# A change to a kernel

A Trainium2 kernel in raw Bass. Each change is traced through the code before it is run; then its result is given, and at the end why.

## The inputs

From the reference program:

~~~python
D_MODEL = 2048
BATCH = 1
SEQ = 512
DEPTH = 1
DEC_BATCH = 8
DEC_SEQ = 8
PAST_LEN = 4096
PAGE_SIZE = 128
HEAD_DIM = 128
N_Q_HEADS = 8
N_KV_HEADS = 2
ATTN_W = N_Q_HEADS * HEAD_DIM
KV_W = N_KV_HEADS * HEAD_DIM
LRU_W = D_MODEL // 2
N_LRU_BLOCKS = 8
LRU_BLOCK = LRU_W // N_LRU_BLOCKS
CONV_W = 4
LRU_C = 8.0
MIX_W = ATTN_W + LRU_W
IN_W = ATTN_W + 2 * KV_W + 2 * LRU_W
D_FF = 4 * D_MODEL
WINDOW = 128
ATTN_BLOCK = WINDOW
N_BUCKETS = 32
MAX_DISTANCE = 128
N_META = 16
EPS = 1e-6
kernel_name = "hymba_griffin_swa_sink_hybrid_step"
_drawn_inputs = setup_inputs
def setup_inputs(seed: int = 0) -> dict:
    key = jax.random.key(seed)
    ks = jax.random.split(key, 32)
    f32 = jnp.float32
    def nrm(k, shape, scale):
        return jax.random.normal(k, shape, f32) * scale
    kv_buf = min(WINDOW, PAST_LEN)
    u = jax.random.uniform(ks[15], (DEPTH, LRU_W), f32, 0.9, 0.999)
    a0 = u ** (1.0 / LRU_C)
    lru_lambda = jnp.log(a0) - jnp.log1p(-a0)
    return {
        "x_prompt": nrm(ks[0], (BATCH, SEQ, D_MODEL), 1.0),
        "x_sample": nrm(ks[1], (DEC_BATCH, DEC_SEQ, D_MODEL), 1.0),
        "cache_k_win": nrm(ks[2], (DEPTH, DEC_BATCH, kv_buf, N_KV_HEADS, HEAD_DIM), 1.0),
        "cache_v_win": nrm(ks[3], (DEPTH, DEC_BATCH, kv_buf, N_KV_HEADS, HEAD_DIM), 1.0),
        "state_conv": nrm(ks[4], (DEPTH, DEC_BATCH, CONV_W - 1, LRU_W), 1.0),
        "state_lru": nrm(ks[5], (DEPTH, DEC_BATCH, LRU_W), 0.5),
        "meta_tokens": nrm(ks[6], (N_META, D_MODEL), 1.0),
        "norm_mix_g": 1.0 + nrm(ks[7], (DEPTH, D_MODEL), 0.02),
        "w_in": nrm(ks[8], (DEPTH, D_MODEL, IN_W), D_MODEL ** -0.5),
        "conv_w": nrm(ks[9], (DEPTH, CONV_W, LRU_W), CONV_W ** -0.5),
        "conv_b": nrm(ks[10], (DEPTH, LRU_W), 0.01),
        "w_gate_a": nrm(ks[11], (DEPTH, N_LRU_BLOCKS, LRU_BLOCK, LRU_BLOCK), LRU_BLOCK ** -0.5),
        "b_gate_a": nrm(ks[12], (DEPTH, LRU_W), 0.01),
        "w_gate_x": nrm(ks[13], (DEPTH, N_LRU_BLOCKS, LRU_BLOCK, LRU_BLOCK), LRU_BLOCK ** -0.5),
        "b_gate_x": nrm(ks[14], (DEPTH, LRU_W), 0.01),
        "lru_lambda": lru_lambda,
        "attn_sinks": nrm(ks[16], (DEPTH, N_Q_HEADS), 1.0),
        "rel_bias": nrm(ks[17], (N_BUCKETS, N_Q_HEADS), 0.5),
        "attn_out_g": 1.0 + nrm(ks[18], (DEPTH, ATTN_W), 0.02),
        "rec_out_g": 1.0 + nrm(ks[19], (DEPTH, LRU_W), 0.02),
        "w_out": nrm(ks[20], (DEPTH, MIX_W, D_MODEL), MIX_W ** -0.5),
        "norm_mlp_g": 1.0 + nrm(ks[21], (DEPTH, D_MODEL), 0.02),
        "w_up": nrm(ks[22], (DEPTH, D_MODEL, D_FF), D_MODEL ** -0.5),
        "w_down": nrm(ks[23], (DEPTH, D_FF, D_MODEL), D_FF ** -0.5),
        "final_norm_g": 1.0 + nrm(ks[24], (D_MODEL,), 0.02),
    }
def setup_inputs(seed=0):
    import zlib
    import numpy as np
    out = dict(_drawn_inputs(seed))
    spreads = {}
    factors = {'b_gate_a': 24.069,
     'b_gate_x': 8.0,
     'attn_sinks': 8.0,
     'attn_out_g': 72.186,
     'rec_out_g': 68.452,
     'norm_mlp_g': 13.315,
     'final_norm_g': 22.616}
    for name, (base, spread) in spreads.items():
        noise = np.random.default_rng([zlib.crc32(name.encode()), seed]).standard_normal(out[name].shape)
        drawn = base * np.exp(spread * noise) if base else spread * noise
        out[name] = __import__('jax').numpy.asarray(drawn.astype(out[name].dtype))
    for name, factor in factors.items():
        out[name] = (out[name] * factor).astype(out[name].dtype)
    return out
~~~

## The kernel

This version passes the check below. Parts that the changes do not touch are left out, as marked.

~~~python
from contextlib import ExitStack
import numpy as np
import concourse.bass as bass
from concourse import mybir
F32 = mybir.dt.float32
F32R = mybir.dt.float32r
ALU = mybir.AluOpType
ACT = mybir.ActivationFunctionType
AX = mybir.AxisListType
P = 128
D_MODEL = 2048
SEQ = 512
# ... lines 13 to 70 left out
UP = D_FF // (2 * P)
DEPTH = KT // 2
DOWN = UP + DEPTH - 1
TILES2 = UP + DOWN
QSLOTS = DEPTH + 1
HW = HA
CW = 4 * HW
def window(v):
    if v < UP:
        return list(range(DEPTH))
    t = v - UP
    return list(range(max(0, t - DEPTH + 1), min(t + 1, UP)))
UP_SLOT = [8, 0, 1, 5, 2, 3, 4, 6]
EARLY = 4
TURN = 4
HEADS_REC = (4, 6)
def quad_at(v, j):
    return UP_SLOT[j] if v < UP else (DEPTH - 1 + j) % QSLOTS
def quad_number(v, j):
    return j if v < UP else DEPTH + j
SUMMED = range(1, DEPTH + 1)
def diffs_before(n):
    return 3 * (n - sum(DEPTH + j < n for j in SUMMED))
FIN_BANKS = [(3, 1), (7, 5)]
X_OPERAND = [0, 1, 2, 5, 4, 3, 6]
SEEDED = [1, 2, 5, 6]
W_FREED = [5, 6, 7, 3]
# ... lines 98 to 104 stand in the diff
PD = [sum(4 if _w in PLAIN else 7 for _w in range(_v)) for _v in range(TILES2 + 1)]
STRASSEN = [sum(_w not in PLAIN for _w in range(_v)) for _v in range(TILES2 + 1)]
X3_SLOT = 4
def before(v):
    return max(w for w in range(v) if w not in PLAIN)
def plain_bank(v):
    return 4 * ((v - UP + 1) % 2)
AHEAD = 4
SPARE = (5, 7)
HOMES = 11
HOME = []
for _v in range(TILES2):
    _t = _v - UP
    if 1 <= _t <= 3:
        HOME.append(1 + _t)
    elif _t > UP:
        HOME.append(5 + _t - UP - 1)
    else:
        HOME.append(_v % 2)
def stores_before(v):
    return sum(HOME[w] == HOME[v] for w in range(min(v, 2 * UP - 1)) if not UP <= w < FIRST_SEEDED)
def added_before(v):
    return sum(HOME[w] == HOME[v] for w in range(UP, min(v, FIRST_SEEDED)))
def loads_upto(v):
    return sum(HOME[w] == HOME[v] for w in range(FIRST_SEEDED, v + 1))
def norm_blocks(cols):
    c0, width = cols
# ... lines 132 to 148 left out
def hymba_layer(nc, weights, x_t, params, consts, rel_bias, onehot, gy_mask, w_gates, cache_kt, cache_v,
# ... lines 150 to 152 left out
    hid_dram = nc.dram_tensor("hid_dram", [UP, P, CW], F32, kind="Internal").ap()
    hid_s = nc.dram_tensor("hid_s", [len(SUMMED), P, CW], F32, kind="Internal").ap()
    h_dram = nc.dram_tensor("h_dram", [DEPTH, P, CW], F32, kind="Internal").ap()
# ... lines 156 to 162 left out
    def sb(name, shape, dt, offset):
        return nc.alloc_sbuf_tensor_at(name, [P] + shape, dt, offset=offset)
    def small(name, shape, dt=F32):
        return sb(name, shape, dt, region(4 * int(np.prod(shape))))
    QUAD = 2 * 7 * HW * 4
    CB = CW * 4
    quads_at = region(QSLOTS * QUAD)
# ... lines 170 to 172 left out
    t2_at = region(SLAB * 4)
    pairs_at = region(3 * 2 * SLAB * 4)
    reg_a = quads_at
    reg_low = reg_a + 2 * KT * TILE
    reg_x = quads_at + 5 * QUAD
    reg_h = quads_at + (QSLOTS - 1) * QUAD
    xact = sb("xact", [2, 2, KT // 2, T], F32R, reg_a)
    def act_tile(lo, k):
        return xact[:, k // 8, lo, k % 8, :]
    ring_at = blocks_at + 3 * SLAB * 4
    w_raw = sb("w_raw", [RAW, SLAB], F32, ring_at)
    ring_at += RAW * SLAB * 4
    w_hi = [sb(f"w_hi{i}", [SLAB_K, P], F32R, ring_at + SLAB * 4 * o) for i, o in enumerate((2, 1, 5, 6))]
    w_lo = [sb(f"w_lo{i}", [SLAB_K, P], F32R, ring_at + SLAB * 4 * o) for i, o in enumerate((3, 4, 0, 7))]
    par = small("par", [NPAR])
    con = small("con", [2, P])
    rb = small("rb", [T])
    nrm = small("nrm", [4, 5])
    nrm_b = small("nrm_b", [4, 6])
    lut = small("lut", [1])
    assert top[0] <= nc.sbuf_usable_end, top[0] - nc.sbuf_usable_end
    quad = sb("quad", [QSLOTS, 2, 7, HW], F32R, quads_at)
    stage = sb("stage", [2, 4, HW], F32, stage_at)
    quad_in = sb("quad_in", [2, 4, HW], F32, stage_at + CB)
    diff = sb("diff", [4, HW], F32, stage_at + 3 * CB)
    diff_b = sb("diff_b", [4, HW], F32, quads_at + 5 * QUAD)
    late = sb("late", [2, 6, HW], F32, stage_at + CB)
# ... lines 200 to 206 stand in the diff
    fin_b = sb("fin_b", [3, 4, HW], F32, quads_at + 4 * QUAD)
    fin_sq = sb("fin_sq", [4, HW], F32, stage_at + 2 * CB)
    fin_acc = sb("fin_acc", [4, HW], F32, stage_at + 3 * CB)
    fin_diag = sb("fin_diag", [2, HW], F32, quads_at + 5 * QUAD)
    fin_sum = sb("fin_sum", [2, HW], F32, quads_at + 5 * QUAD + 4 * HW * 4)
    fin_last = sb("fin_last", [4, HW], F32, quads_at + 5 * QUAD + 6 * HW * 4)
    fin_rb = sb("fin_rb", [2, HW], F32, quads_at + 5 * QUAD + 2 * HW * 4)
    def home(v):
        b = HOME[v]
        if b < 2:
            return stage[:, b, :, :]
        if b < 5:
            return ramp[:, b - 2, :, :]
        return fin[:, b - 5, :, :] if b < 8 else fin_b[:, b - 8, :, :]
    top[0] = reg_low
    gate_w = small("gate_w", [2, P])
    conv_out = small("conv_out", [NB, 9, HIST])
    lru_out = small("lru_out", [NB, 1 + DEC_B])
    stat = small("stat", [3, 6, GQ])
    mlp_b = small("mlp_b", [T])
    assert top[0] <= reg_x
    top[0] = reg_x + KT * TILE
    acc = small("acc", [T])
    sq = small("sq", [2, T])
    sp2 = small("sp2", [NB])
    spt = small("spt", [4, NB])
    half_b = small("half_b", [2, NB])
# ... lines 234 to 351 left out
    prod_done = sem("prod_done")
    evac = sem("evac")
    s1_ready = sem("s1_ready")
    p4_ready = sem("p4_ready")
    x3_landed = sem("x3_landed")
    x3_hi = sem("x3_hi")
    x3_lo = sem("x3_lo")
    plain_copied = sem("plain_copied")
# ... lines 360 to 412 left out
    def w_operand(v, i):
        if v in PLAIN:
# ... lines 415 to 417 left out
    def w_half(v, i, lo):
        return w_pair[:, (PD[v] + i) % 3, lo, 0:len(window(v)), :]
# ... lines 420 to 452 left out
    def _(sp):
# ... lines 454 to 481 left out
        def w_load(v, b):
# ... lines 483 to 485 left out
            if g >= 6:
                vo, bo = divmod(g - 6, 4)
                sp.wait_ge(wl_ready, PD[vo] + (bo + 1 if vo in PLAIN else W_FREED[bo]))
            elif g == 3:
                sp.wait_ge(hi_ready, SLABS)
                sp.wait_ge(lo_ready, SLABS)
            elif g == 5:
# ... lines 493 to 498 left out
        def store_hid(v):
            sp.wait_ge(hid_squared, v + 1)
            sp.dma_start(hid_dram[v], home_flat(v)).then_inc(home_stored[HOME[v]], 16)
        def store_sum(v):
            sp.wait_ge(evac, EV[v + 1])
# ... lines 504 to 517 left out
        def upper_load(j):
# ... lines 519 to 521 left out
            sp.dma_start(quad_src(n)[:, 0:3, :].rearrange("p b n -> p (b n)"), hid_dram[j, :, 0:3 * HW]).then_inc(hid_landed, 16)
        def sums_load(j):
            k = SUMMED.index(j)
            sp.wait_ge(s_stored, 16 * (k + 1))
            sp.dma_start(diff_buf(DEPTH + j).rearrange("p b n -> p (b n)"), hid_s[k]).then_inc(s_landed[j % 2], 16)
        def hid_load(j):
            n = DEPTH + j
            sp.wait_ge(quad_lo, n)
            if j == 0:
                sp.wait_ge(diff_lo, DEPTH)
            if j - 1 not in SUMMED:
                sp.wait_ge(diff_ready, diffs_before(n))
            sp.wait_ge(home_stored[HOME[j]], 16 * (stores_before(j) + 1))
            if j not in SUMMED:
                sp.dma_start(quad_src(n).rearrange("p b n -> p (b n)"), hid_dram[j]).then_inc(hid_landed, 16)
                return
            sp.dma_start(quad_src(n)[:, 0:3, :].rearrange("p b n -> p (b n)"), hid_dram[j, :, 0:3 * HW]).then_inc(hid_landed, 16)
            if j != 2:
                sp.wait_ge(diff_lo, n if j in (1, 8) else n - 1)
            k = SUMMED.index(j)
            sp.wait_ge(s_stored, 16 * (k + 1))
            sp.dma_start(diff_buf(n).rearrange("p b n -> p (b n)"), hid_s[k]).then_inc(s_landed[j % 2], 16)
        for b in range(4):
            w_load(0, b)
        w_load(1, 0)
        w_load(1, 1)
        for v in range(TILES2):
            if v == UP:
                for b in (2, 3):
                    w_load(v + 1, b)
                for b in (0, 1):
                    w_load(v + 2, b)
                sp.wait_ge(prod_done, PD[UP])
                sums_load(2)
                continue
            if v == 2 * UP - 1:
                sp.wait_ge(prod_done, PD[v])
                for t in (1, 2, 3):
                    base_load(2 * UP + t)
            if v == 2 * UP:
                sp.wait_ge(prod_done, PD[v])
                for t in (4, 5, 6):
                    base_load(2 * UP + t)
            if FIRST_SEEDED < v <= 2 * UP - 1:
                store_sum(v - 1)
            if v < UP:
                w_load(v + 1, 2)
                if v >= 1:
                    store_hid(v - 1)
            if FIRST_SEEDED - 1 <= v < 2 * UP and HOME[v + 1] < 2:
                base_load(v + 1)
            if v > UP:
# ... lines 574 to 580 stand in the diff
            if v == UP - 14:
                hid_load(0)
            if v == UP - 8:
                hid_load(1)
            if UP + 1 < v < 2 * UP - 2:
                hid_load(v - UP + 2)
            w_load(v + 2, 0)
            w_load(v + 2, 1)
            if v == UP + 1:
                hid_load(3)
            if v == UP + 1:
                store_hid(UP - 1)
            if v - 1 in SUMMED:
                k = SUMMED.index(v - 1)
                sp.wait_ge(s_summed, 3 * k + 3)
                sp.dma_start(hid_s[k], diff[:, :, :].rearrange("p b n -> p (b n)")).then_inc(s_stored, 16)
        def y_store(half, f):
            b = 2 * half
            sp.dma_start(y_t[(f - 1) % DEPTH, :, b:b + 2, :], home(2 * UP - 1 + f)[:, b:b + 2, :]).then_inc(stored, 16)
        for half, f in ((1, 3), (1, 4), (1, 5), (1, 0), (1, 6), (1, 7), (1, 1), (0, 3), (0, 4), (1, 2), (0, 5), (0, 0),
                        (0, 6), (0, 1), (0, 7), (0, 2)):
            if f < 3:
                sp.wait_ge(y_pool_ready, (1 - half) * 3 + f + 1)
            else:
                sp.wait_ge(y_ready, (1 - half) * 5 + f - 2)
            y_store(half, f)
        sp.wait_ge(h_stored, 48 * DEPTH)
# ... lines 608 to 613 left out
    def _(pe):
# ... lines 615 to 824 left out
        pe.wait_ge(o_added, NU)
        token_sums(acc, bank=4)
        pe.wait_ge(pt_copied, NU)
        slab(S_OUT + 2, 2, 0, 0, True, True, att_ready_k)
        pe.wait_ge(h_half, 2)
        slab(S_OUT + 3, 3, 1, 0, True, True, late_spread)
        pe.wait_ge(group_out, G_OUT + 1)
        with pe.Fori(1, KT // 2 - TURN // 2) as j:
            for b in range(4):
                if b % 2:
                    pe.wait_ge(group_out, j * 2 + (G_OUT + b // 2))
                else:
                    pe.wait_ge(h_half, j * 2 + b // 2)
                slab(j * 4 + S_OUT + b, b, b % 2, 8 - 8 * (b % 2), True, True)
        for i in range(SLABS_OUT - 2 * TURN, SLABS_OUT):
            m = i - (SLABS_OUT - 2 * TURN) + KT - TURN
            if m == KT - TURN:
                pe.wait_ge(h_half, m)
            elif m < KT + 2:
                pe.wait_ge(group_out, G_OUT + m - 1)
            else:
                pe.wait_ge(h_ready, m - 5)
            slab(S_OUT + i, i % RING, i % 2, 0 if i < SLABS_OUT - TURN else 8, True, True,
                 head=HEADS_REC if i == SLABS_OUT - 1 else ())
        def bank_free(v, i):
            if v == 0:
                if i < 4:
# ... lines 852 to 861 stand in the diff
                pe.wait_ge(p4_ready, STRASSEN[v])
            else:
                at = {1: 1, 3: 2, 4: 4, 5: 5, 6: EVACS[v - 1]}[i]
                pe.wait_ge(evac, EV[v - 1] + at)
        def product(v, i, quads, opens, closes):
            wh, wl = w_half(v, i, 0), w_half(v, i, 1)
            sow = not (v >= FIRST_SEEDED and i in SEEDED)
            for j in quads:
                k, slot = j - window(v)[0], quad_at(v, j)
                for step, (w, lo) in enumerate(((wh, 0), (wh, 1), (wl, 0))):
                    ins = nc.tensor.matmul(ps[:, i, 0:HW], w[:, k, :], quad[:, slot, lo, X_OPERAND[i], :],
                                           start=sow and opens and j == quads[0] and step == 0,
                                           stop=closes and j == quads[-1] and step == 2, skip_group_check=not sow)
            if closes:
                ins.then_inc(prod_done, 1)
        def first_unit():
            early, late_q = list(range(EARLY)), list(range(EARLY, DEPTH))
            for i0, landed in ((0, quad_lo), (3, diff_lo)):
                trio = range(i0, i0 + 3)
                for i in trio:
                    bank_free(0, i)
                    pe.wait_ge(wl_ready, i + 1)
                    if i == i0:
                        pe.wait_ge(landed, EARLY)
                    product(0, i, early, True, False)
                for j in late_q[:-2]:
                    pe.wait_ge(landed, j + 1)
                    for i in trio:
                        product(0, i, [j], False, False)
                pe.wait_ge(landed, DEPTH - 1)
                product(0, i0, late_q[-2:-1], False, False)
                pe.wait_ge(landed, DEPTH)
                product(0, i0, late_q[-1:], False, True)
                for i in trio[1:]:
                    product(0, i, late_q[-2:], False, True)
            pe.wait_ge(h_added, KT)
            token_sums(acc)
            bank_free(0, 6)
            pe.wait_ge(wl_ready, 7)
            product(0, 6, window(0), True, True)
        def plain_free(v, f):
            if v == UP:
                pe.wait_ge(evac, EV[UP - 1] + (5 if f == 0 else 7))
            elif v == UP + 1 and f == 0:
                pe.wait_ge(s1_ready, UP)
                pe.wait_ge(evac, EV[UP - 1] + 1)
            elif v == UP + 1:
# ... lines 909 to 915 stand in the diff
        def plain_unit(v):
            quads = window(v)
            for i, (k, f) in enumerate(((0, 0), (0, 1), (1, 1), (1, 0))):
                if k == 0:
                    plain_free(v, f)
                pe.wait_ge(wl_ready, PD[v] + i + 1)
                if i == 0:
                    pe.wait_ge(quad_lo, quad_number(v, quads[-1]) + 1)
                    if v == UP:
                        pe.wait_ge(x3_lo, 1)
                wh, wl = w_half(v, i, 0), w_half(v, i, 1)
                for j in quads:
                    for h in range(2):
                        for step, (w, lo) in enumerate(((wh, 0), (wh, 1), (wl, 0))):
                            if k == 0 and h == 1:
                                x = quad[:, X3_SLOT, lo, j, :]
                            else:
                                x = quad[:, quad_at(v, j), lo, k + k * h, :]
                            ins = nc.tensor.matmul(ps[:, plain_bank(v) + 2 * f + h, 0:HW], w[:, j - quads[0], :], x,
                                                   start=k == 0 and j == quads[0] and step == 0,
                                                   stop=k == 1 and j == quads[-1] and step == 2)
                ins.then_inc(prod_done, 1)
        def unit(v):
            if v == 0:
                first_unit()
                return
            if v in PLAIN:
                plain_unit(v)
                return
            quads = window(v)
            newest = quad_number(v, quads[-1])
            for i in range(7):
                bank_free(v, i)
                pe.wait_ge(wl_ready, PD[v] + i + 1)
                if i == 0:
                    pe.wait_ge(quad_lo, newest + 1)
                if i == 3:
                    pe.wait_ge(diff_lo, newest + 1)
                product(v, i, quads, True, True)
                if v == 1 and i == 0:
# ... lines 956 to 984 left out
    def _(act):
        def w_high(s, slot, free=True):
# ... lines 987 to 989 left out
            nc.scalar.activation(w_hi[slot][:, :, :], w_raw[:, slot % RAW, :].rearrange("p (k n) -> p k n", k=SLAB_K),
                                 ACT.Copy).then_inc(hi_ready, 1)
# ... lines 992 to 997 left out
        def x_high(k):
            nc.scalar.activation(act_tile(0, k)[:, :], x_raw[:, k, :], ACT.Copy, scale=col("g_mix", k))\
# ... lines 1000 to 1028 left out
        def gate_high(n):
            act.wait_ge(gate_landed, (n + 1) * 16)
            nc.scalar.activation(gate_hi[:, :, :], gate_w[:, :, :], ACT.Copy).then_inc(gate_hi_ready, 1)
        def conv_high(n):
            act.wait_ge(conv_ready, n + 1)
            nc.scalar.activation(xc_hi[:, :], xc[:, :], ACT.Copy).then_inc(xc_hi_ready, 1)
# ... lines 1035 to 1110 left out
        nc.scalar.activation(v_tok[:, 1:5, :, :].rearrange("p b g d -> p (b g d)").rearrange("p (c n) -> p c n", c=2),
                             ps[:, 4:6, :], ACT.Copy).then_inc(v_copied, 1)
        nc.scalar.activation(v_tok[0:META, 0, :, :], ps[0:META, 6, 0:KV * P].rearrange("p (g d) -> p g d", g=KV),
                             ACT.Copy).then_inc(v_copied, 1)
        nc.scalar.activation(v_tok[0:TS, 5, :, :], ps[0:TS, 7, 0:KV * P].rearrange("p (g d) -> p g d", g=KV),
                             ACT.Copy).then_inc(v_copied, 1)
# ... lines 1117 to 1138 left out
        def pt_copy(u):
# ... lines 1140 to 1143 left out
            if kind == "prompt" and i > 0:
                nc.scalar.activation(probs_t[:, :, :, :], ps[:, 0:2, :].rearrange("p c (h n) -> p c h n", h=GQ),
                                     ACT.Copy).then_inc(pt_copied, 1)
            elif kind == "prompt":
                nc.scalar.activation(probs_t[0:META, 0, :, :], ps[0:META, 0, :].rearrange("p (h n) -> p h n", h=GQ),
                                     ACT.Copy).then_inc(act_step, 1)
                nc.scalar.activation(probs_t[:, 1, :, :], ps[:, 1, :].rearrange("p (h n) -> p h n", h=GQ),
                                     ACT.Copy).then_inc(pt_copied, 1)
            else:
                nc.scalar.activation(probs_t[:, 0, 0, :], ps[:, 0, 0:P], ACT.Copy).then_inc(act_step, 1)
                nc.scalar.activation(probs_t[0:TS, 1, 0, :], ps[0:TS, 1, 0:P], ACT.Copy).then_inc(pt_copied, 1)
        def out(u):
            kind, i, g = UNITS[u]
            act.wait_ge(o_ready, u + 1)
            if kind == "prompt":
                nc.scalar.activation(q[:, g * GQ:(g + 1) * GQ, META + i * P:META + (i + 1) * P],
                              ps[:, 2 + u % 2, 0:GQ * P].rearrange("p (h n) -> p h n", h=GQ), ACT.Copy).then_inc(o_copied, 1)
            else:
                c0 = TP + 32 * i
                nc.scalar.activation(q[:, g * GQ:(g + 1) * GQ, c0:c0 + 32].rearrange("p h (b t) -> p b h t", b=4),
                              ps[:, 2 + u % 2, 0:P].rearrange("p (b h t) -> p b h t", b=4, h=GQ), ACT.Copy).then_inc(o_copied, 1)
# ... lines 1165 to 1173 left out
        for u in range(NU + 1):
            if 2 <= u < NU:
                exps(u)
            if u < NB:
                nc.scalar.activation(act_tile(0, 8 + u)[:, META:T], rec[:, u, META:T], ACT.Copy).then_inc(xhi_ready, 1)
# ... lines 1179 to 1193 left out
        for k in range(HEADS):
            nc.scalar.activation(act_tile(0, k)[:, META:T], q[:, k, META:T], ACT.Copy, scale=col("g_att", k)).then_inc(xhi_ready, 1)
# ... lines 1196 to 1203 left out
        def store_h(j):
# ... lines 1205 to 1208 left out
            act.dma_start(at[:, 3 * HW:CW], part[:, 3, :]).then_inc(h_stored, 16)
        def gain_h(n):
# ... lines 1211 to 1213 left out
            nc.scalar.activation(quad_src(n)[:, 0:4:3, :], halves(h_tile(2 * n)), ACT.Copy,
                                 scale=col("g_mlp", 2 * n)).then_inc(u_ready, 1)
            nc.scalar.activation(quad_src(n)[:, 1:3, :], halves(h_tile(2 * n + 1)), ACT.Copy,
                                 scale=col("g_mlp", 2 * n + 1)).then_inc(u_ready, 1)
        def gain_late(n):
# ... lines 1219 to 1221 left out
            elif n == 6:
# ... lines 1223 to 1227 left out
            nc.scalar.activation(dst[0], halves(h_tile(2 * n)), ACT.Copy, scale=col("g_mlp", 2 * n)).then_inc(u_ready, 1)
            nc.scalar.activation(dst[1], halves(h_tile(2 * n + 1)), ACT.Copy, scale=col("g_mlp", 2 * n + 1)).then_inc(u_ready, 1)
        def quad_high(n):
# ... lines 1231 to 1237 left out
            elif n < DEPTH:
# ... lines 1239 to 1248 left out
            else:
# ... lines 1250 to 1252 left out
                elif n <= DEPTH + 2:
                    act.wait_ge(prod_done, PD[UP - 1] + 3)
                else:
                    act.wait_ge(prod_done, PD[UP if n <= 2 * DEPTH else UP + n - DEPTH - 1])
            if EARLY <= n < DEPTH:
                nc.scalar.activation(quad[:, quad_slot(n), 0, 0, :], h_tile(2 * n)[:, 0:HW], ACT.Copy,
                                     scale=col("g_mlp", 2 * n))
                nc.scalar.activation(quad[:, quad_slot(n), 0, 1:3, :], halves(h_tile(2 * n + 1)), ACT.Copy,
                                     scale=col("g_mlp", 2 * n + 1)).then_inc(quad_hi, 1)
                return
            nc.scalar.activation(quad[:, quad_slot(n), 0, 0:3, :], quad_src(n)[:, 0:3, :], ACT.Copy).then_inc(quad_hi, 1)
        def diff_high(n):
# ... lines 1265 to 1270 left out
            if n in (DEPTH + 1, DEPTH + 2):
                act.wait_ge(prod_done, PD[UP])
            nc.scalar.activation(quad[:, quad_slot(n), 0, 3:7, :], diff_buf(n), ACT.Copy).then_inc(diff_hi, 1)
        def w_round(v, i):
            if v >= TILES2:
                return
            o = PD[v] + i
            if o >= 3:
                act.wait_ge(prod_done, o - 2)
            else:
                act.wait_ge(slab_used, SLABS - 3 + [0, 1, 3][i])
            if v in PLAIN:
                blk_wait(act, v, i)
            elif i in (0, 1, 6):
                blk_wait(act, v, {0: 0, 1: 3, 6: 2}[i])
            else:
                act.wait_ge(w_summed, 4 * STRASSEN[v] + {4: 1, 3: 2, 2: 3, 5: 4}[i])
            nc.scalar.activation(w_half(v, i, 0), w_operand(v, i), ACT.Copy).then_inc(wh_ready, 1)
        def seed(v, i):
            k = SEEDED.index(i)
            if k == 0:
                act.wait_ge(base_landed[HOME[v]], 16 * loads_upto(v))
            if i == 2:
                act.wait_ge(p4_ready, STRASSEN[v])
            else:
                act.wait_ge(evac, EV[v - 1] + {1: 1, 5: 5, 6: EVACS[v - 1]}[i])
            nc.scalar.activation(ps[:, i, 0:HW], home(v)[:, {1: 0, 2: 3, 5: 2, 6: 1}[i], :], ACT.Copy,
                                 scale=1.0 if i in (1, 2) else -1.0).then_inc(seeded, 1)
        def square_hid(u):
            act.wait_ge(relu_ready, u + 1)
            nc.scalar.activation(home(u), home(u), ACT.Square).then_inc(hid_squared, 1)
        def first_product(v):
            act.wait_ge(prod_done, PD[v] + 1)
            if v >= 1:
                act.wait_ge(evac, EV[before(v)] + 2)
            nc.scalar.activation(part[:, 0, :], ps[:, 0, 0:HW], ACT.Copy).then_inc(s1_ready, 1)
        def fourth_product(v):
            act.wait_ge(prod_done, PD[v] + 3)
            if v >= 1:
                act.wait_ge(evac, EV[before(v)] + 4)
# ... lines 1311 to 1317 stand in the diff
            nc.scalar.activation(home(v)[:, 0, :], ps[:, plain_bank(v), 0:HW], ACT.Copy).then_inc(plain_copied, 1)
        def plain_unit(v):
            n = quad_formed(v)
            w_round(v, 3)
            if v == UP + 1:
                diff_high(n - 1)
            if upper_formed(v) is not None:
                quad_high(n)
            w_round(v + 1, 0)
            if v == UP + 1:
                square_hid(UP - 1)
            w_round(v + 1, 1)
            if v > UP:
                diff_high(n)
            w_round(v + 1, 2)
            plain_copy(v)
        def unit(v):
            if v in PLAIN:
                plain_unit(v)
                return
            n = quad_formed(v)
            more = FIRST_SEEDED <= v + 1 < TILES2
            first_product(v)
            w_round(v, 3)
            w_round(v, 4)
            if 2 <= v <= UP:
                square_hid(v - 1)
            if upper_formed(v) is not None:
                quad_high(n)
            if v == TILES2 - 1:
                fin_square(6)
            w_round(v, 5)
            fourth_product(v)
            w_round(v, 6)
            if v == 1:
                square_hid(0)
            if n is not None:
                diff_high(n)
            if v == UP - 1:
                quad_high(DEPTH + 1)
            if 2 * UP <= v < TILES2 - 1:
                fin_square(v - 2 * UP)
            w_round(v + 1, 0)
            if more:
                seed(v + 1, 1)
                seed(v + 1, 2)
            w_round(v + 1, 1)
            if v == UP - 1:
                x3_high()
# ... lines 1367 to 1431 left out
        def fin_square(f):
            v = 2 * UP - 1 + f
            act.wait_ge(evac, EV[v + 1])
# ... lines 1435 to 1441 left out
        def gain_fin(f):
# ... lines 1443 to 1445 left out
            nc.scalar.activation(home(v)[:, 0:4:3, :], home(v)[:, 0:4:3, :], ACT.Copy, scale=col("g_fin", 2 * p))\
                .then_inc(fin_scaled, 1)
            nc.scalar.activation(home(v)[:, 1:3, :], home(v)[:, 1:3, :], ACT.Copy, scale=col("g_fin", 2 * p + 1))\
# ... lines 1449 to 1454 left out
        for b, at in ((0, 1), (2, 5), (3, 6), (1, 7)):
            act.wait_ge(evac, EV[v] + at)
# ... lines 1457 to 1459 left out
        for half in (1, 0):
            act.wait_ge(spread_ready, 9 - 2 * half)
            nc.scalar.activation(fin_rb[:, half, :], ps[:, FIN_BANKS[half][1], 0:HW], ACT.Copy).then_inc(fin_rb_ready, 1)
    @block.gpsimd
    def _(pool):
        step = Steps(pool, pool_step)
        def w_low(s, slot, free=True):
# ... lines 1467 to 1470 left out
            nc.gpsimd.tensor_tensor(w_lo[slot][:, :, :], w_raw[:, slot % RAW, :].rearrange("p (k n) -> p k n", k=SLAB_K),
                                    w_hi[slot][:, :, :].bitcast(F32), ALU.subtract).then_inc(lo_ready, 1)
# ... lines 1473 to 1533 left out
        for u in range(NU):
            if u < NB:
                pool.wait_ge(xhi_ready, KT + u + 1)
                nc.gpsimd.tensor_tensor(act_tile(1, 8 + u)[:, META:T], rec[:, u, META:T], act_tile(0, 8 + u)[:, META:T].bitcast(F32),
                                        ALU.subtract).then_inc(rec_lo_ready, 1)
# ... lines 1539 to 1549 left out
                nc.gpsimd.tensor_tensor(acc[:, c0:c0 + n], s[:, 0, :], s[:, 1, :], ALU.add).then_inc(o_added, 1)
            else:
                step(nc.gpsimd.tensor_tensor(s[:, 0, :], s[:, 0, :], s[:, 1, :], ALU.add))
                nc.gpsimd.tensor_tensor(acc[:, c0:c0 + n], acc[:, c0:c0 + n], s[:, 0, :], ALU.add).then_inc(o_added, 1)
            pool.wait_ge(o_added, u + 1)
        def add_h(m, slot):
            pool.wait_ge(h_squared, m + 1)
            if isinstance(m, int) and m == 0:
                pool.wait_ge(sums_ready, 3)
                nc.gpsimd.tensor_copy(acc[:, META:T], sq[:, 0, META:T]).then_inc(h_added, 1)
            else:
                pool.wait_ge(h_added, m)
                nc.gpsimd.tensor_tensor(acc[:, META:T], acc[:, META:T], sq[:, slot, META:T], ALU.add).then_inc(h_added, 1)
        for b in range(3):
            w_low(S_OUT + 4 + b, b)
        add_h(0, 0)
        w_low(S_OUT + 7, 3)
        add_h(1, 1)
        with pool.Fori(1, KT // 2 - TURN // 2) as j:
            for b in range(2):
                w_low(j * 4 + S_OUT + 4 + 2 * b, 2 * b)
                w_low(j * 4 + S_OUT + 5 + 2 * b, 2 * b + 1)
                add_h(j * 2 + b, b)
        for i in range(SLABS_OUT - TURN, SLABS_OUT):
            w_low(S_OUT + i, i % RING)
        pool.wait_ge(h_stored, 48 * DEPTH)
        for u in range(UP, FIRST_SEEDED):
            pool.wait_ge(evac, EV[u + 1])
# ... lines 1578 to 1584 stand in the diff
            pool.wait_ge(fin_rb_ready, 2 - half)
            r = fin_rb[:, half:half + 1, :].to_broadcast([P, 2, HW])
            for f in range(3):
                y = home(2 * UP - 1 + f)[:, 2 * half:2 * half + 2, :]
                nc.gpsimd.tensor_tensor(y, y, r, ALU.mult).then_inc(y_pool_ready, 1)
    @block.vector
    def _(dve):
        step = Steps(dve, dve_step)
        v = nc.vector
        def diagonals(n, features, cols=NORM_ALL, bank=7, at=nrm, dst=diag, meanwhile=None):
            starts, rest = norm_blocks(cols)
            nb = len(starts)
            full = (nb - 1) * P
            root, var, r, a = (at[:, i, 0:nb] for i in range(4))
            dve.wait_ge(sums_ready, n + 1)
            v.tensor_scalar(var, ps[:, bank, BANK - 8:BANK - 8 + nb], 1.0 / features, EPS, ALU.mult, ALU.add)\
                .then_inc(var_ready, 1)
            if meanwhile is not None:
                meanwhile()
            dve.wait_ge(var_ready, n + 1)
            dve.wait_ge(root_ready, n + 1)
            step(v.reciprocal(r, root))
            step(v.scalar_tensor_tensor(a, var, -0.5, r, ALU.mult, ALU.mult))
            step(v.tensor_tensor(a, a, r, ALU.mult))
            step(v.scalar_tensor_tensor(r, a, 1.5, r, ALU.add, ALU.mult))
            step(v.tensor_tensor(dst[:, full:full + rest], ident[:, P - rest:P], r[:, nb - 1:nb].to_broadcast([P, rest]),
                                 ALU.mult))
            v.tensor_tensor(dst[:, 0:full].rearrange("p (b n) -> p b n", n=P),
# ... lines 1613 to 1639 left out
        def slab_low(s, slot=None):
            slot = s % RING if slot is None else slot
            dve.wait_ge(hi_ready, s + 1)
            v.tensor_tensor(w_lo[slot][:, :, :], w_raw[:, slot % RAW, :].rearrange("p (k n) -> p k n", k=SLAB_K),
                            w_hi[slot][:, :, :].bitcast(F32), ALU.subtract).then_inc(lo_ready, 1)
        def x_low(k):
            dve.wait_ge(xhi_ready, k + 1)
            v.scalar_tensor_tensor(act_tile(1, k)[:, :], x_raw[:, k, :], col("g_mix", k), act_tile(0, k)[:, :].bitcast(F32),
                                   ALU.mult, ALU.subtract).then_inc(xlo_ready, 1)
# ... lines 1649 to 1673 left out
        def rec_block(n):
# ... lines 1675 to 1699 left out
            v.tensor_tensor(gate_lo[:, :, :], gate_w[:, :, :], gate_hi[:, :, :].bitcast(F32), ALU.subtract).then_inc(gate_lo_ready, 1)
            dve.wait_ge(xc_hi_ready, n + 1)
            v.tensor_tensor(xc_lo[:, :], xc[:, :], xc_hi[:, :].bitcast(F32), ALU.subtract).then_inc(xc_lo_ready, 1)
# ... lines 1703 to 1768 left out
        def front(u):
# ... lines 1770 to 1791 left out
            v.tensor_tensor(st[:, 2, hs_], sink, st[:, 0, hs_], ALU.subtract).then_inc(negmax_ready, 1)
# ... lines 1793 to 1815 left out
        for k in range(HEADS):
            dve.wait_ge(xhi_ready, KT + NB + k + 1)
            v.scalar_tensor_tensor(act_tile(1, k)[:, META:T], q[:, k, META:T], col("g_att", k), act_tile(0, k)[:, META:T].bitcast(F32),
                                   ALU.mult, ALU.subtract).then_inc(xlo_ready, 1)
# ... lines 1820 to 1839 left out
        def quad_diff(n):
# ... lines 1841 to 1850 left out
            v.tensor_tensor(d[:, 0:2, :], a1122, a21.to_broadcast([P, 2, HW]), ALU.subtract).then_inc(diff_ready, 1)
            dve.wait_ge(diff_ready, diffs_before(n) + 1)
            v.scalar_tensor_tensor(d[:, 2, :], d[:, 1, :], -1.0, a11, ALU.mult, ALU.subtract).then_inc(diff_ready, 1)
            dve.wait_ge(diff_ready, diffs_before(n) + 2)
            v.scalar_tensor_tensor(d[:, 3, :], a12, -1.0, d[:, 2, :], ALU.mult, ALU.subtract).then_inc(diff_ready, 1)
        def quad_low(n):
# ... lines 1857 to 1859 left out
            if EARLY <= n < DEPTH:
                hi, lo = (quad[:, quad_slot(n), i] for i in range(2))
                v.scalar_tensor_tensor(lo[:, 0, :], h_tile(2 * n)[:, 0:HW], col("g_mlp", 2 * n), hi[:, 0, :].bitcast(F32),
                                       ALU.mult, ALU.subtract)
                v.scalar_tensor_tensor(lo[:, 1:3, :], halves(h_tile(2 * n + 1)), col("g_mlp", 2 * n + 1),
                                       hi[:, 1:3, :].bitcast(F32), ALU.mult, ALU.subtract).then_inc(quad_lo, 1)
                return
            v.tensor_tensor(quad[:, quad_slot(n), 1, 0:3, :], quad_src(n)[:, 0:3, :], quad[:, quad_slot(n), 0, 0:3, :].bitcast(F32), ALU.subtract)\
                .then_inc(quad_lo, 1)
        def diff_low(n):
            dve.wait_ge(diff_hi, n + 1)
            v.tensor_tensor(quad[:, quad_slot(n), 1, 3:7, :], diff_buf(n),
                            quad[:, quad_slot(n), 0, 3:7, :].bitcast(F32), ALU.subtract).then_inc(diff_lo, 1)
        def w_rest(u, i):
            if u >= TILES2:
                return
            dve.wait_ge(wh_ready, PD[u] + i + 1)
            if u == 0 and i == 1:
                dve.wait_ge(slab_used, SLABS - 1)
            v.tensor_tensor(w_half(u, i, 1), w_operand(u, i), w_half(u, i, 0).bitcast(F32), ALU.subtract).then_inc(wl_ready, 1)
        def w_sum(u, k):
            if u >= TILES2 or u in PLAIN:
# ... lines 1882 to 1890 left out
            if k in (0, 2):
                dve.wait_ge(wl_ready, PD[u] + 1 + k // 2)
# ... lines 1893 to 1895 left out
        def hid_sums(j):
# ... lines 1897 to 1903 left out
            v.tensor_tensor(diff[:, 0:2, :], c[:, 0:3:2, :], c[:, 3:4, :].to_broadcast([P, 2, HW]), ALU.subtract)\
                .then_inc(s_summed, 1)
            dve.wait_ge(s_summed, 3 * k + 1)
            v.scalar_tensor_tensor(diff[:, 2, :], diff[:, 1, :], -1.0, c[:, 0, :], ALU.mult, ALU.subtract).then_inc(s_summed, 1)
            dve.wait_ge(s_summed, 3 * k + 2)
            v.scalar_tensor_tensor(diff[:, 3, :], c[:, 1, :], -1.0, diff[:, 2, :], ALU.mult, ALU.subtract).then_inc(s_summed, 1)
        def relu(u):
            dve.wait_ge(evac, EV[u + 1])
# ... lines 1912 to 1920 left out
        def bank(i):
            return ps[:, i, 0:HW]
        def evac_c11(u):
            dve.wait_ge(prod_done, PD[u] + 2)
            dve.wait_ge(s1_ready, STRASSEN[u] + 1)
            if u - 2 in SUMMED:
                dve.wait_ge(s_summed, 3 * (u - 2))
            if u < FIRST_SEEDED:
                home_free(dve, u)
            v.tensor_tensor(home(u)[:, 0, :], bank(1), part[:, 0, :], ALU.add).then_inc(evac, 1)
        def evac_u2(u):
            dve.wait_ge(prod_done, PD[u] + 4)
            v.tensor_tensor(part[:, 2, :], bank(3), part[:, 0, :], ALU.add).then_inc(evac, 1)
        def evac_u3(u):
            dve.wait_ge(prod_done, PD[u] + 5)
            dve.wait_ge(evac, EV[u] + 2)
            v.scalar_tensor_tensor(part[:, 3, :], bank(4), -1.0, part[:, 2, :], ALU.mult, ALU.subtract).then_inc(evac, 1)
        def evac_c22(u):
            dve.wait_ge(p4_ready, STRASSEN[u] + 1)
            v.tensor_tensor(home(u)[:, 3, :], part[:, 1, :], bank(4), ALU.subtract).then_inc(evac, 1)
        def evac_c12(u):
            dve.wait_ge(prod_done, PD[u] + 6)
            dve.wait_ge(evac, EV[u] + 3)
            v.tensor_tensor(home(u)[:, 2, :], part[:, 3, :], bank(5), ALU.subtract).then_inc(evac, 1)
        def evac_c22_rest(u):
            dve.wait_ge(evac, EV[u] + 5)
            v.tensor_tensor(home(u)[:, 3, :], home(u)[:, 3, :], home(u)[:, 2, :], ALU.subtract).then_inc(evac, 1)
        def evac_c21(u):
            dve.wait_ge(prod_done, PD[u] + 7)
# ... lines 1950 to 1956 stand in the diff
            home_free(dve, u)
            b = plain_bank(u)
            v.tensor_copy(home(u)[:, 1:3, :], ps[:, b + 2:b + 4, 0:HW]).then_inc(evac, 1)
        def evac_sum(u):
            dve.wait_ge(prod_done, PD[u] + 4)
            dve.wait_ge(evac, EV[u] + 1)
            v.tensor_tensor(home(u)[:, 3, :], bank(plain_bank(u) + 1), home(u)[:, 2, :], ALU.add).then_inc(evac, 1)
        def plain_unit(u):
            n = quad_formed(u)
            w_rest(u, 3)
            if u == UP + 1:
                relu(UP - 1)
            if upper_formed(u) is not None:
                quad_low(n)
            w_rest(u + 1, 0)
            w_sum(u + 1, 0)
            w_sum(u + 1, 1)
            if u == UP + 1:
                diff_low(n - 1)
                w_rest(u + 1, 1)
                evac_second(u)
            else:
                evac_second(u)
                w_rest(u + 1, 1)
            w_sum(u + 1, 2)
            w_rest(u + 1, 2)
            evac_sum(u)
            w_sum(u + 1, 3)
            if u > UP:
                diff_low(n)
        def unit(u):
            if u in PLAIN:
                plain_unit(u)
                return
            n, d = quad_formed(u), diff_formed(u)
            w_rest(u, 3)
            if 2 <= u <= UP:
                relu(u - 1)
            if u == 1:
                rb_half(0)
            if d is not None and d - DEPTH not in SUMMED:
                quad_diff(d)
            evac_c11(u)
            w_rest(u, 4)
            if upper_formed(u) is not None:
                quad_low(n)
            w_rest(u, 5)
            evac_u2(u)
            w_rest(u, 6)
            if n is not None:
                diff_low(n)
            if u == UP - 1:
                quad_low(DEPTH + 1)
            if u == 1:
                rb_half(1)
                dve.wait_ge(rb_ready, 5)
                relu(0)
            evac_u3(u)
            evac_c22(u)
            if u - 1 in SUMMED:
# ... lines 2017 to 2035 left out
            if u == UP - 1:
                x3_low()
# ... lines 2038 to 2294 left out
~~~

## The check

Each version is built for the chip and then run in the instruction-level simulator with its race detector on. The run must end, and the outputs must be finite and agree with the reference within bounds. A version can fail by a data race, a semaphore race, a deadlock, NaN or inf, wrong values, a read of memory that it has not written, or a refusal by the build. The simulator fills memory that was never written with NaN and refuses most reads of bytes that still belong to an earlier tile. The race detector takes semaphore waits and drains, with what follows from them, as order. Queue order serves between TensorE's matmuls and transposes, except in the row-tile case below; on another engine it does not order a compute instruction's write after an earlier compute instruction's read, whatever the distance. It also counts as data races, when nothing orders them, two engines on one PSUM bank and 32-partition quadrant, reads included; two matmuls from different row tiles of one tiling mode into one bank and quadrant; and two Pool instructions in which different Q7 cores both read or both write the same 16 partitions, the cores being counted from each operand's start partition. A wait on an engine's compute instruction covers its earlier compute instructions. Most reads of SBUF or PSUM bytes last written under another tensor's name are refused, padding included.

## Change 1, to the kernel above

~~~diff
--- before.py
+++ after.py
@@ -98,7 +98,7 @@
 W_AT = [0]
 for _v in range(TILES2):
     W_AT.append(W_AT[-1] + 4 * P * P * len(window(_v)))
-PLAIN = (UP, UP + 1, UP + 2)
+PLAIN = (UP, UP + 1, UP + 2, UP + 3)
 FIRST_SEEDED = UP + DEPTH
 EVACS = [2 if _v in PLAIN else 7 if _v < UP or _v >= 2 * UP - 1 else 6 for _v in range(TILES2)]
 EV = [sum(EVACS[:_v]) for _v in range(TILES2 + 1)]
@@ -200,7 +200,7 @@
     part = sb("part", [4, HW], F32, sums_at)
     blk = sb("blk", [6, SLAB], F32, blocks_at)
     w_t2 = sb("w_t2", [SLAB], F32, t2_at)
-    x3_raw = sb("x3_raw", [3, HW], F32, quads_at + X3_SLOT * QUAD + QUAD // 2)
+    x3_raw = sb("x3_raw", [4, HW], F32, quads_at + X3_SLOT * QUAD + QUAD // 2)
     w_pair = sb("w_pair", [3, 2, SLAB_K, P], F32R, pairs_at)
     ramp = sb("ramp", [3, 4, HW], F32, quads_at + 6 * QUAD)
     fin = sb("fin", [3, 4, HW], F32, quads_at + 3 * QUAD)
@@ -574,7 +574,7 @@
                 w_load(v + 1, 2)
             if v == UP - 1:
                 sp.wait_ge(prod_done, PD[UP - 1] + 3)
-                sp.dma_start(x3_raw[:, :, :], hid_dram[0:3, :, 3 * HW:CW].rearrange("j p n -> p j n")).then_inc(x3_landed, 16)
+                sp.dma_start(x3_raw[:, :, :], hid_dram[0:4, :, 3 * HW:CW].rearrange("j p n -> p j n")).then_inc(x3_landed, 16)
             w_load(v + 1, 3)
             if v == UP - 1:
                 upper_load(2)
@@ -852,10 +852,10 @@
                     pe.wait_ge(h_ready, KT - 1 + i // 2)
             elif v >= FIRST_SEEDED and i in SEEDED:
                 pe.wait_ge(seeded, 4 * (v - FIRST_SEEDED) + SEEDED.index(i) + 1)
-            elif v == UP + 3 and i in (0, 4):
-                pe.wait_ge(plain_copied, {0: 2, 4: 3}[i])
-            elif v == UP + 3:
-                pe.wait_ge(evac, {1: EV[v - 2] + 2, 2: EV[v - 2] + 1, 3: EV[v - 2] + 1, 5: EV[v - 1] + 2, 6: EV[v - 1] + 1}[i])
+            elif v == UP + 4 and i in (0, 4):
+                pe.wait_ge(plain_copied, {0: 4, 4: 3}[i])
+            elif v == UP + 4:
+                pe.wait_ge(evac, {1: EV[v - 1] + 2, 2: EV[v - 1] + 1, 3: EV[v - 1] + 1, 5: EV[v - 2] + 2, 6: EV[v - 2] + 1}[i])
             elif i == 0:
                 pe.wait_ge(s1_ready, STRASSEN[v])
             elif i == 2:
@@ -909,7 +909,7 @@
                 pe.wait_ge(p4_ready, UP)
                 pe.wait_ge(evac, EV[UP - 1] + 2)
             elif f == 0:
-                pe.wait_ge(plain_copied, 1)
+                pe.wait_ge(plain_copied, v - UP - 1)
                 pe.wait_ge(evac, EV[v - 2] + 2)
             else:
                 pe.wait_ge(evac, EV[v - 2] + 1)
@@ -1311,7 +1311,7 @@
             nc.scalar.activation(part[:, 1, :], ps[:, 2, 0:HW], ACT.Copy).then_inc(p4_ready, 1)
         def x3_high():
             act.wait_ge(x3_landed, 16)
-            nc.scalar.activation(quad[:, X3_SLOT, 0, 0:3, :], x3_raw[:, :, :], ACT.Copy).then_inc(x3_hi, 1)
+            nc.scalar.activation(quad[:, X3_SLOT, 0, 0:4, :], x3_raw[:, :, :], ACT.Copy).then_inc(x3_hi, 1)
         def plain_copy(v):
             act.wait_ge(prod_done, PD[v] + 4)
             home_free(act, v)
@@ -1578,7 +1578,7 @@
             if u in PLAIN:
                 pool.wait_ge(plain_copied, u - UP + 1)
             if UP < u < UP + 4:
-                pool.wait_ge(prod_done, PD[UP + 3] + 3 * (u - UP) - 2)
+                pool.wait_ge(prod_done, PD[UP + 4] + 3 * (u - UP) - 2)
             pool.dma_start(h_dram[u - UP], home(u).rearrange("p b n -> p (b n)"), accum_op=ALU.add).then_inc(home_added[HOME[u]], 16)
         pool.wait_ge(fin_scaled, 6)
         for half in (1, 0):
@@ -1950,7 +1950,7 @@
             v.tensor_tensor(home(u)[:, 1, :], part[:, 3, :], bank(6), ALU.subtract).then_inc(evac, 1)
         def x3_low():
             dve.wait_ge(x3_hi, 1)
-            v.tensor_tensor(quad[:, X3_SLOT, 1, 0:3, :], x3_raw[:, :, :], quad[:, X3_SLOT, 0, 0:3, :].bitcast(F32), ALU.subtract)\
+            v.tensor_tensor(quad[:, X3_SLOT, 1, 0:4, :], x3_raw[:, :, :], quad[:, X3_SLOT, 0, 0:4, :].bitcast(F32), ALU.subtract)\
                 .then_inc(x3_lo, 1)
         def evac_second(u):
             dve.wait_ge(prod_done, PD[u] + 3)
~~~

### Trace

1. The hunks.
   - `PLAIN` gains UP + 3. This moves PD, STRASSEN, EVACS, EV, `before`, and the path of unit UP + 3 on every engine.
   - `x3_raw` grows from `[3, HW]` to `[4, HW]`, in slot `X3_SLOT` at offset `QUAD // 2`.
   - The SP DMA into `x3_raw` takes `hid_dram[0:4]`. Its wait line is unchanged.
   - `bank_free` special-cases UP + 4 in place of UP + 3, on `plain_copied` and `evac`.
   - `plain_free` waits `plain_copied` for v - UP - 1.
   - `x3_high` covers blocks 0:4 of the hi half.
   - Pool waits are based on PD[UP + 4].
   - `x3_low` covers blocks 0:4 of the lo half.

2. Constants. D_FF = 8192 gives UP = 32; KT = 16 (2048/128) gives DEPTH = 8, QSLOTS = 9, TILES2 = 71 and FIRST_SEEDED = 40. PLAIN is now 32, 33, 34, 35. The windows are 32:[0], 33:[0,1], 34:[0,1,2], 35:[0,1,2,3]. EVACS[35] becomes 2, and STRASSEN[36] = 32.

3. PSUM banks. `plain_bank` gives 32→4, 33→0, 34→4, 35→0. In unit 35, f = 0 writes banks 0 and 1, and f = 1 writes banks 2 and 3. Before f = 0, `plain_free(35, 0)` waits `plain_copied` 2, which is the copy of bank 0 by unit 33, and EV[33] + 2, which is `evac_sum(33)` reading bank 1. Before f = 1 it waits EV[33] + 1, which is `evac_second(33)` reading banks 2 and 3. For unit 34 the new expression gives 1, the copy of unit 32 from bank 4, with EV[32] + 2. Both trips agree with the readers.

4. Is unit 36 guarded bank by bank? Bank 0 waits `plain_copied` 4 (unit 35). Bank 1 waits EV[35] + 2, its `evac_sum`. Banks 2 and 3 wait EV[35] + 1. Bank 4 waits `plain_copied` 3 (unit 34). Bank 5 waits EV[34] + 2 and bank 6 waits EV[34] + 1. The parity swap between the old and new lines is right, so this hunk holds.

5. The Pool stores. For u = 33, 34, 35 the wait is prod_done PD[36] + 1, + 4, + 7. Unit 36 is Strassen with seven products, so + 7 is reachable. `u in PLAIN` now also adds `plain_copied` 4 for u = 35, which `plain_copy(35)` supplies. EV[u + 1] for 35 is EV[35] + 2. All are met.

6. The `part` banks. `before(36)` is 31, so `first_product(36)` waits EV[31] + 2, which is `evac_u2(31)` done. `s1_ready` for unit 36 must reach STRASSEN[36] + 1 = 33, and the 32 earlier Strassen units plus this one give 33. The count agrees.

7. Does unit 35 have every X operand? In `plain_unit`, k = 0, h = 1 reads `quad[:, X3_SLOT, lo, j, :]` for j in 0..3. Index 3 is new. The hi part comes from `x3_high` (0:4) and the lo part from `x3_low` (0:4). The source is `hid_dram[3]`, block 3, stored by `store_hid(3)` much earlier. So the value of the fourth block exists. What remains is the lifetime of the place it is put in.

8. Bytes of the new block. `quad` is `[QSLOTS, 2, 7, HW]`, so slot 4 starts at 4 * QUAD, and its lo half at 4 * QUAD + QUAD // 2, with seven blocks of HW * 4 bytes. `x3_raw[3]` starts 3 * HW * 4 bytes past that, so it is exactly `quad[:, 4, 1, 3, :]`. Who still reads that block? `UP_SLOT = [8, 0, 1, 5, 2, 3, 4, 6]` puts j = 6 in slot 4 for every v < UP. Unit 31 has window 0..7, so it reads slot 4 at `X_OPERAND[i]` with `X_OPERAND = [0, 1, 2, 5, 4, 3, 6]`. Products 0, 1 and 2 read blocks 0, 1 and 2; product 3 reads block 5; product 4 reads block 4; product 5 reads block 3.

9. What orders the DMA against product 5? The DMA is issued at v == UP - 1 after `sp.wait_ge(prod_done, PD[UP - 1] + 3)`. That value says products 0, 1 and 2 of unit 31 are finished, which frees blocks 0..2 only. The old three-block DMA needed exactly that. Product 5 is finished at PD[31] + 6.

10. Could another SP wait before the DMA supply + 6? At v = 31, `w_load(32, 2)` has number 130 if four blocks are counted per unit, so it looks at (31, 0) and waits wl_ready PD[31] + W_FREED[0] = PD[31] + 5. That is the low half of operand 4. Its ACT predecessor `w_round(31, 4)` waits prod_done o - 2 = PD[31] + 2. `store_hid(30)` waits hid_squared 31, and the square of unit 30 runs in unit 31 after `w_round(31, 4)`, again behind early products only. The `hid_load` calls come later in the body and not at v = 31. `w_load(32, 3)` comes after the DMA. No printed wait reaches + 6. Lines 483 to 485 are left out, but the wait on `wl_ready` in `w_load` is printed.

11. The other direction: does product 5 wait for the DMA? `bank_free(31, 5)` waits evac, and `wl_ready` PD[31] + 6 comes from `w_round(31, 5)`, which needs prod_done PD[31] + 4 (o - 2 + 1 being + 3, so precisely + 3, which corrects the figure just given). None of these involves `x3_landed`, which is waited only in `x3_high`. So the DMA write to `quad[:, 4, 1, 3, :]` and the matmul reads of it with lo = 1 at step 1 are unordered both ways.

12. Do the high and low writes have the same trouble? `x3_high` in unit 31 follows `w_round(32, 1)`, where o = PD[32] + 1 waits prod_done PD[32] - 1 = PD[31] + 6. Product 5 is finished there, so the hi block 3 write is ordered. `x3_low` follows `x3_hi`. The writes by the engines are safe and only the DMA is early.

13. Slot 4 at the other end: quad j = 6 goes to slot (7 + 6) % 9 = 4, needed by unit 38. Its copy waits `prod_done` only to PD[UP] explicitly. `quad_formed` is left out; if quad 14 is formed in unit 37, `first_product(37)` has already waited PD[37] + 1, past unit 35. No fault shows there.

14. Weighing. Banks, counts and Pool waits hold. The fourth block of `x3_raw` is written by a DMA released three products too soon, over an operand that product 5 of unit 31 still reads. The conflict exists on every schedule. The DMA may well land before product 5, so the read could alternatively be refused for the other tensor's name, or give wrong sums. The missing order is the primary fault, and a data race is the expected report.

Verdict before the run: it fails with a data race (chance of passing: 4 in 100).

### Result

The version failed with a data race.

~~~text
RaceCondition: Single-core race (core 0)
READ(quad_65) without proper synchronization with prior op WRITE(x3_raw_74) that updates x3_landed to 16, but this READ only waited on x3_landed >= 0. The prior op is SDMA packets on HWDGE queue of SP (qSPDynamicHW) engines 0,1,2,3,4,5,6,7,8,9,10,11,12,13,14,15 (#275 on engine 0).
Prior Instruction I-529 :  SP DMACopy wait:S[prod_done]>=220 out=[dt.float32@x3_raw_74_set:[[1152, 128], [288, 4], [1, 288]]] in=[dt.float32@hid_dram_set+864:[[1152, 128], [147456, 4], [1, 288]]] queue=qSPDynamicHW mode=Copy oob_is_err=True cce_op=AluOpType.bypass single_packet=False ant_dge_precooked=True  update:S[x3_landed]+=16
Current Instruction I-9740 :  PE Matmult out=[dt.float32@ps_set+2560:[[4096, 128], [1, 288]]] in=[dt.float32r@quad_65_set+19008:[[36288, 128], [1, 288]], dt.float32r@w_pair_75_set+768:[[6144, 128], [1, 128]]] start_tensor_calc=False stop_tensor_calc=False tile_size=(128, 128) tile_position=(0, 0) 
~~~

## Trying a fix

Steps 8, 9 and 11 found it. I-529's wait, 220, is PD[31] + 3; I-9740 reads `quad` at 19008 = 66 * 288, slot 4, low block 3, into bank 5 (2560 / 512). The DMA must wait PD[31] + 6 = 223; unit 35 needs the fourth block.

~~~diff
--- before.py
+++ after.py
@@ -574,5 +574,5 @@
                 w_load(v + 1, 2)
             if v == UP - 1:
-                sp.wait_ge(prod_done, PD[UP - 1] + 3)
+                sp.wait_ge(prod_done, PD[UP - 1] + 6)
                 sp.dma_start(x3_raw[:, :, :], hid_dram[0:4, :, 3 * HW:CW].rearrange("j p n -> p j n")).then_inc(x3_landed, 16)
             w_load(v + 1, 3)
~~~

At 223, products 0, 1, 2 and 5 of unit 31, the only readers of blocks 0 to 3, are finished. The new risk is a deadlock: SP holds back `w_load(32, 3)` and `upper_load(2)`, but the printed lines show product 5 needing neither, and `x3_high` comes after `w_round(31, 6)`. The left-out `upper_formed` and `quad_formed` likely agree. A second fault in the longer `PLAIN` range stays possible, though steps 3 to 6 found its counts right. Chance of passing: 86 in 100.

The patched version passed the check.

The run confirms the printed line: `prod_done` 223 orders the four-block load behind product 5, and the check passes with UP + 3 kept in `PLAIN`. It was not run on a chip. This cures the fault. It gives up an overlap: blocks 0 to 2, and the SP loads queued behind them, now also wait for products 3, 4 and 5. That `upper_formed` and `quad_formed` agree was a guess at left-out lines. The printed lines alone did not show product 5 independent of `upper_load(2)`, since `quad_high` and `quad_low`, where `upper_formed(31)` gives a quad, stand before `w_round(31, 5)` and `w_rest(31, 5)`; the pass shows no deadlock there.

## Why change 1 failed

The rule that decides the case, that a write over bytes another engine still reads needs order from semaphore waits or drains, or from what follows from them, comes from the check's text and the message. The Trainium skill, on its page "Trainium Architecture — The Big Picture", calls unsynced concurrent access to the same memory a real hazard. Before the change the same wait was enough, because `x3_raw` ended at block 2, whose last reader it covered. On a chip product 5 could read raw hidden values as its low half and give wrong sums (not run).

The trace in hindsight. The verdict before the run was right and by the real cause: steps 8 and 9 decided it. Step 11 corrected its own + 4 to + 3 on the spot, but its expression o - 2 + 1 is wrong: the wait is o - 2 with o = PD[31] + 5. Step 10 assumed the block number in `w_load` from left-out lines, and step 13 guessed when quad 14 is formed. Step 7 called the store of `hid_dram[3]` "much earlier" without quoting a wait. The patched version passes with the same bank and Pool waits as steps 3 to 5, which supports their closing. Of step 14's alternatives, neither a refused read nor wrong sums was reported.

To carry over. When a buffer laid over a live operand grows by a block, find which product reads that block last and compare it with the count that the waits before the write guarantee, since a permuted operand order can put the next block's last read several products later.
